# A change to a kernel

A Trainium2 kernel in Tile. Each change is traced through the code before it is run; then its result is given, and at the end why.

## The inputs

From the reference program:

~~~python
D_MODEL = 1024
BATCH = 1
SEQ = 256
DEPTH = 2
CTX_LEN = 256
GRID_W = 64
D_FF = 2816
N_MOD = 9
EPS = 1e-6
D_MIX = 1024
F_GROUPS = 4
F_GROUP_DIM = 64
F_W = F_GROUPS * F_GROUP_DIM
CONV_HEADS = 4
CONV_HEAD_DIM = 64
CONV_W = CONV_HEADS * CONV_HEAD_DIM
CONV_K = 3
MLA_HEADS = 8
QK_NOPE = 64
QK_ROPE = 32
V_DIM = 64
Q_LORA = 384
KV_LORA = 256
MLA_OUT = MLA_HEADS * V_DIM
ROPE_BASE = 10000.0
AXIS_ROPE = QK_ROPE // 2
Q_BLOCK = 128
ATTN_SCALE = (QK_NOPE + QK_ROPE) ** -0.5
OFF_F = 0
OFF_CB = OFF_F + F_W
OFF_CC = OFF_CB + CONV_W
OFF_CX = OFF_CC + CONV_W
OFF_Q = OFF_CX + CONV_W
OFF_KV = OFF_Q + Q_LORA
OFF_KR = OFF_KV + KV_LORA
IN_COLS = OFF_KR + QK_ROPE
kernel_name = "hybrid_fourier_conv_mla_macaron_dit"
_drawn_inputs = setup_inputs
def setup_inputs(seed: int = 0) -> dict:
    key = jax.random.key(seed)
    ks = jax.random.split(key, 24)
    L, D = DEPTH, D_MODEL
    def nrm(k, shape, scale):
        return jax.random.normal(k, shape, jnp.float32) * scale
    def gain(k, shape):
        return 1.0 + 0.02 * jax.random.normal(k, shape, jnp.float32)
    return {
        "x": nrm(ks[0], (BATCH, SEQ, D), 1.0),
        "c": nrm(ks[1], (BATCH, D), 1.0),
        "ctx": nrm(ks[2], (BATCH, CTX_LEN, D), 1.0),
        "c_ctx": nrm(ks[3], (D,), 1.0),
        "w_mod": nrm(ks[4], (L, D, N_MOD * D), 0.5 * D ** -0.5),
        "b_mod": nrm(ks[5], (L, N_MOD * D), 0.02),
        "ffn1_norm": gain(ks[6], (L, D)),
        "ffn1_w_in": nrm(ks[7], (L, D, 2 * D_FF), D ** -0.5),
        "ffn1_w_out": nrm(ks[8], (L, D_FF, D), D_FF ** -0.5),
        "mix_norm": gain(ks[9], (L, D)),
        "w_in": nrm(ks[10], (L, D, IN_COLS), D ** -0.5),
        "conv_w": nrm(ks[11], (L, CONV_K, CONV_W), CONV_K ** -0.5),
        "q_norm": gain(ks[12], (L, Q_LORA)),
        "w_uq": nrm(ks[13], (L, Q_LORA, MLA_HEADS * (QK_NOPE + QK_ROPE)), Q_LORA ** -0.5),
        "kv_norm": gain(ks[14], (L, KV_LORA)),
        "w_ukv": nrm(ks[15], (L, KV_LORA, MLA_HEADS * (QK_NOPE + V_DIM)), KV_LORA ** -0.5),
        "w_out": nrm(ks[16], (L, D_MIX, D), D_MIX ** -0.5),
        "ffn2_norm": gain(ks[17], (L, D)),
        "ffn2_w_in": nrm(ks[18], (L, D, 2 * D_FF), D ** -0.5),
        "ffn2_w_out": nrm(ks[19], (L, D_FF, D), D_FF ** -0.5),
        "final_norm": gain(ks[20], (D,)),
    }
def setup_inputs(seed=0):
    import zlib
    import numpy as np
    out = dict(_drawn_inputs(seed))
    spreads = {}
    factors = {'ctx': 3.698,
     'ffn1_norm': 8.0,
     'mix_norm': 5.768,
     'q_norm': 41.082,
     'kv_norm': 48.456,
     'ffn2_norm': 45.338,
     'final_norm': 8.786}
    for name, (base, spread) in spreads.items():
        noise = np.random.default_rng([zlib.crc32(name.encode()), seed]).standard_normal(out[name].shape)
        drawn = base * np.exp(spread * noise) if base else spread * noise
        out[name] = __import__('jax').numpy.asarray(drawn.astype(out[name].dtype))
    for name, factor in factors.items():
        out[name] = (out[name] * factor).astype(out[name].dtype)
    return out
~~~

## The kernel

This version passes the check below.

~~~python
from contextlib import ExitStack
import numpy as np
import concourse.bass as bass
import concourse.tile as tile
from concourse import mybir
F32 = mybir.dt.float32
F32R = mybir.dt.float32r
I32 = mybir.dt.int32
AF = mybir.ActivationFunctionType
ALU = mybir.AluOpType
AX = mybir.AxisListType
PSUM = bass.MemoryType.PSUM
P = 128
D = 1024
NT = 256
DEPTH = 2
D_FF = 2816
NJ = D_FF // P
KD = D // P
HEADS = 8
NOPE, ROPE, VD = 64, 32, 64
Q_LORA, KV_LORA = 384, 256
KQ, KKV = Q_LORA // P, KV_LORA // P
GRID_W = 64
EPS = 1e-6
SCALE = (NOPE + ROPE) ** -0.5
THIRDS = ((0, 8), (8, 15), (15, 22))
NSV = 107
SV_B, SV_F1, SV_MX, SV_F2, SV_Q, SV_KV, SV_CONV = 0, 72, 80, 88, 96, 99, 101
HALVES = ((0, 256), (256, 512))
R2 = 60
STG = 3
NST = 2
def emit(ctx, tc, io):
    nc = tc.nc
    pe, dve, act, pool, sp = nc.tensor, nc.vector, nc.scalar, nc.gpsimd, nc.sync
    cpool = ctx.enter_context(tc.tile_pool(name="cpool", bufs=1))
    sbp = ctx.enter_context(tc.tile_pool(name="sbp", bufs=1))
    psp = ctx.enter_context(tc.tile_pool(name="psp", bufs=1, space=PSUM))
    cnt = [0]
    def nm(s):
        cnt[0] += 1
        return f"{s}{cnt[0]}"
    def r2(dt=F32R, w=512):
        return sbp.tile([P, w], dt, tag="r2", bufs=R2, name=nm("r"))
    def r1():
        return sbp.tile([P, 256], F32, tag="r1", bufs=8, name=nm("h"))
    def hl(n):
        if n <= 256:
            t = r2()
            return t[:, :256], t[:, 256:512]
        return r2(), r2()
    def small(shape, dt=F32):
        return sbp.tile(shape, dt, tag="sm", bufs=32, name=nm("s"), padded_shape=[P, 2])
    def mmps():
        return psp.tile([P, 512], F32, tag="mm", bufs=6, name=nm("p"))
    def auxps():
        return psp.tile([P, 512], F32, tag="aux", bufs=1, name=nm("x"))
    X = [cpool.tile([P, 512], F32, name=f"X{k}", tag=f"X{k}") for k in range(KD)]
    sv = cpool.tile([P, DEPTH, NSV], F32, name="sv")
    fng = cpool.tile([P, KD], F32, name="fng")
    cT = cpool.tile([P, KD, 2], F32, name="cT")
    ident = cpool.tile([P, P], F32, name="ident")
    m4 = cpool.tile([P, P], F32, name="m4")
    qmask = cpool.tile([P, 2], F32, name="qmask")
    ones = cpool.tile([P, 1], F32, name="ones")
    sp.dma_start(out=cT, in_=io["cT"])
    sp.dma_start(out=sv, in_=io["sv"])
    sp.dma_start(out=ident, in_=io["ident"])
    for k in range(KD):
        sp.dma_start(out=X[k], in_=io["xT"][:, k])
    sp.dma_start(out=m4, in_=io["m4"])
    sp.dma_start(out=qmask, in_=io["qmask"])
    sp.dma_start(out=fng, in_=io["fng"])
    dve.memset(ones, 1.0)
    sc = cpool.tile([P, KD, 32], F32, name="sc")
    dve.memset(sc, 0.0)
    act.activation(sc[:, :, 0:2], cT, AF.Silu)
    modc = [cpool.tile([P, 2, 72], F32, name=f"modc{l}", tag=f"modc{l}") for l in range(DEPTH)]
    Gs = [[cpool.tile([P, 2, KD], F32, name=f"G{l}{i}", tag=f"G{l}{i}") for i in range(3)] for l in range(DEPTH)]
    hg = [[cpool.tile([P, 2, KD], F32, name=f"hg{l}{i}", tag=f"hg{l}{i}") for i in range(3)] for l in range(DEPTH)]
    def load(src, w):
        t = sbp.tile([P, 2048], F32, tag="raw", bufs=3, name=nm("w"))
        sp.dma_start(out=t[:, :w], in_=src)
        return t
    def split(raw, o, w):
        h = sbp.tile([P, 1024], F32R, tag="wh", bufs=4, name=nm("wh"))
        l = sbp.tile([P, 1024], F32R, tag="wl", bufs=4, name=nm("wl"))
        act.copy(h[:, :w], raw[:, o:o + w])
        dve.tensor_tensor(out=l[:, :w], in0=raw[:, o:o + w], in1=h[:, :w].bitcast(F32), op=ALU.subtract)
        return h, l
    def load_split(src, widths):
        raw = load(src, sum(widths))
        out, o = [], 0
        for w in widths:
            out.append(split(raw, o, w))
            o += w
        return out
    def mm3(ps, w, x, start, stop):
        (wh, wl), (xh, xl) = w, x
        pe.matmul(ps, wh, xh, start=start, stop=False)
        pe.matmul(ps, wh, xl, start=False, stop=False)
        pe.matmul(ps, wl, xh, start=False, stop=stop)
    def wsl(u, k, n=P):
        return u[0][:, k * n:(k + 1) * n], u[1][:, k * n:(k + 1) * n]
    def xsl(t, a, b):
        return t[0][:, a:b], t[1][:, a:b]
    def acc_mm(ps, unit, xs, a, b, koff=0, n=P):
        nk = len(xs)
        for k in range(nk):
            mm3(ps, wsl(unit, koff + k, n), xsl(xs[k], a, b), k == 0, k == nk - 1)
    def hl_from(src, h, l):
        act.copy(h, src)
        dve.tensor_tensor(out=l, in0=src, in1=h.bitcast(F32), op=ALU.subtract)
    def mod_cols(l, c0, n, view):
        for v in range(2):
            dve.tensor_tensor(out=modc[l][:, v, c0:c0 + n], in0=view(v),
                              in1=sv[:, l, SV_B + c0:SV_B + c0 + n], op=ALU.add)
    def mod_G(l, i, k0=0, k1=KD):
        for v in range(2):
            c0 = (3 * i + 1) * 8
            g0 = (SV_F1, SV_MX, SV_F2)[i]
            dve.scalar_tensor_tensor(
                out=Gs[l][i][:, v, k0:k1], in0=modc[l][:, v, c0 + k0:c0 + k1], scalar=1.0,
                in1=sv[:, l, g0 + k0:g0 + k1], op0=ALU.add, op1=ALU.mult)
    def mod_gate(l, i):
        dve.tensor_scalar(hg[l][i], modc[l][:, :, (3 * i + 2) * 8:(3 * i + 3) * 8],
                          1.0 if i == 1 else 0.5, None, op0=ALU.mult)
    def mod_group(l, g):
        nch = 4 if g < 4 else 2
        np_ = nch * 32
        ps = psp.tile([P, 512], F32, tag="mod", bufs=1, name=nm("m"))
        for k in range(KD):
            raw = load(io["wmod"][l, g, k] if g < 4 else io["wmod4"][l, k], nch * 512)
            for j in range(nch):
                pe.matmul(ps[32 * j:32 * j + 32, :], sc[:, k], raw[:, j * 512:(j + 1) * 512],
                          start=(k == 0), stop=(k == KD - 1), tile_position=(0, 32 * j))
            if k < KD - 1:
                yield
        row = r2(F32)
        act.copy(row[:np_], ps[:np_])
        pt = auxps()
        for b in range(4):
            pe.transpose(pt[:, b * np_:(b + 1) * np_], row[:np_, b * P:(b + 1) * P], ident[:np_, :np_])
        src = pt[:, :4 * np_].rearrange("p (b j e) -> p j b e", b=4, e=32)
        for v in range(2):
            c0, n = g * 16, 4 * nch
            dve.tensor_tensor(out=modc[l][:, v, c0:c0 + n].rearrange("p (j b) -> p j b", b=4),
                              in0=src[:, :, :, v],
                              in1=sv[:, l, SV_B + c0:SV_B + c0 + n].rearrange("p (j b) -> p j b", b=4),
                              op=ALU.add)
        if g == 0:
            mod_G(l, 0)
        if g == 1:
            mod_gate(l, 0)
        if g == 2:
            mod_G(l, 1)
            mod_gate(l, 1)
        if g == 3:
            mod_G(l, 2)
        if g == 4:
            mod_gate(l, 2)
        yield
    def mod_first(q):
        ps = psp.tile([P, 512], F32, tag="mod", bufs=1, name=nm("m"))
        for hf in range(2):
            raw = load(io["wmod0"][q, hf], 2048)
            for j in range(4):
                pe.matmul(ps[32 * j:32 * j + 32, :], sc[:, hf * 4 + j], raw[:, j * 512:(j + 1) * 512],
                          start=(hf == 0), stop=(hf == 1), tile_position=(0, 32 * j))
        row = r2(F32)
        act.copy(row, ps)
        pt = auxps()
        for b in range(4):
            pe.transpose(pt[:, b * P:(b + 1) * P], row[:, b * P:(b + 1) * P], ident)
        red = sbp.tile([P, 4, 2], F32, tag="red", bufs=2, name=nm("e"))
        dve.tensor_reduce(out=red, in_=pt.rearrange("p (b j e) -> p b e j", b=4, e=32)[:, :, 0:2, :],
                          axis=AX.X, op=ALU.add)
        for w in range(2):
            for v in range(2):
                c0 = w * 8 + 2 * q
                dve.tensor_tensor(out=modc[0][:, v, c0:c0 + 2], in0=red[:, 2 * w:2 * w + 2, v],
                                  in1=sv[:, 0, SV_B + c0:SV_B + c0 + 2], op=ALU.add)
        mod_G(0, 0, 2 * q, 2 * q + 2)
    def mod_stream():
        for l in range(DEPTH):
            for g in range(1 if l == 0 else 0, 5):
                for k, _ in enumerate(mod_group(l, g)):
                    yield l * 5 + g if k == KD - 1 else -1
    mods = mod_stream()
    mod_done = [0]
    def mod_step():
        r = next(mods, None)
        if r is not None and r >= 0:
            mod_done[0] = r
    def mod_until(l, g):
        while mod_done[0] < l * 5 + g:
            mod_step()
    class Stats:
        def __init__(self):
            self.acc = {}
        def add(self, t, s):
            a, b = HALVES[s]
            if s not in self.acc:
                self.acc[s] = r1()
                act.activation(self.acc[s], t[:, a:b], AF.Square)
            else:
                sq = r1()
                act.activation(sq, t[:, a:b], AF.Square)
                dve.tensor_tensor(out=self.acc[s], in0=self.acc[s], in1=sq, op=ALU.add)
        def rb(self, s, n, alloc=auxps):
            acc = self.acc.pop(s)
            ps = alloc()
            for tt in range(2):
                pe.matmul(ps[:, tt:tt + 1], acc[:, tt * P:(tt + 1) * P], ones, start=True, stop=True)
            v = small([P, 2])
            dve.tensor_scalar(v, ps[:, 0:2], 1.0 / n, EPS, op0=ALU.mult, op1=ALU.add)
            ih = small([P, 2], I32)
            dve.tensor_scalar(ih, v.bitcast(I32), 1, None, op0=ALU.logical_shift_right)
            y = small([P, 2])
            dve.tensor_scalar(y.bitcast(I32), ih, -1, 0x5F3759DF, op0=ALU.mult, op1=ALU.add)
            for _ in range(3):
                t1 = small([P, 2])
                dve.scalar_tensor_tensor(out=t1, in0=y, scalar=-0.5, in1=y, op0=ALU.mult, op1=ALU.mult)
                t2 = small([P, 2])
                dve.tensor_tensor(out=t2, in0=t1, in1=v, op=ALU.mult)
                y2 = small([P, 2])
                dve.scalar_tensor_tensor(out=y2, in0=t2, scalar=1.5, in1=y, op0=ALU.add, op1=ALU.mult)
                y = y2
            rb = ps[:, P:P + 256]
            for tt in range(2):
                pe.matmul(rb[:, tt * P:(tt + 1) * P], y[:, tt:tt + 1].to_broadcast([P, P]), ident,
                          start=True, stop=True)
            return rb
    def modulate(st, l, i, s, h):
        a, b = HALVES[s]
        rb = st.rb(s, D)
        for k in range(KD):
            t = r1()
            dve.scalar_tensor_tensor(out=t, in0=X[k][:, a:b], scalar=Gs[l][i][:, s, k:k + 1],
                                     in1=rb, op0=ALU.mult, op1=ALU.mult)
            sh = modc[l][:, s, 3 * i * 8 + k:3 * i * 8 + k + 1]
            act.activation(h[k][0][:, a:b], t, AF.Identity, bias=sh)
            dve.scalar_tensor_tensor(out=h[k][1][:, a:b], in0=t, scalar=sh,
                                     in1=h[k][0][:, a:b].bitcast(F32), op0=ALU.add, op1=ALU.subtract)
    def gain_norm(st, src, goff, l, s, out, n):
        a, b = HALVES[s]
        rb = st.rb(s, n, mmps)
        for k, t0 in enumerate(src):
            t = r1()
            dve.scalar_tensor_tensor(out=t, in0=t0[:, a:b], scalar=sv[:, l, goff + k:goff + k + 1],
                                     in1=rb, op0=ALU.mult, op1=ALU.mult)
            hl_from(t, out[k][0][:, a:b], out[k][1][:, a:b])
    def new_h():
        return [hl(512) for _ in range(KD)]
    def update(ps, pa, m, s, gate, st):
        a, b = HALVES[s]
        dve.scalar_tensor_tensor(out=X[m][:, a:b], in0=ps[:, pa:pa + 256], scalar=gate[:, s, m:m + 1],
                                 in1=X[m][:, a:b], op0=ALU.mult, op1=ALU.add)
        if st is not None:
            st.add(X[m], s)
    def proj_out(unit, xs, gate, st, ss, stagger):
        lead = 8 - stagger if len(ss) == 2 else 8
        w = {}
        for m in range(lead):
            ps = mmps()
            u, ko = unit(m)
            acc_mm(ps[:, :256 * len(ss)], u, xs, 0, 256 * len(ss), ko)
            for s in ss:
                update(ps, 256 * s, m, s, gate, st)
        for m in range(lead, 8):
            w[m] = unit(m)
        for s in ss:
            a, b = HALVES[s]
            for m in range(lead, 8):
                ps = mmps()
                acc_mm(ps[:, :256], w[m][0], xs, a, b, w[m][1])
                update(ps, 0, m, s, gate, st)
    def unit_cache(src, nk, per, step=None):
        got = {}
        def unit(m):
            i = m // per
            if i not in got:
                if step is not None:
                    step()
                us = load_split(src(i // 2), [per * nk * P] * 2)
                got[i // 2 * 2], got[i // 2 * 2 + 1] = us
            return got[i], (m % per) * nk
        return unit
    def ffn(l, i, st, ss, want, stagger, nstag):
        win = io["f1in" if i == 0 else "f2in"]
        wo = io["f1out" if i == 0 else "f2out"]
        n = 256 * len(ss)
        h = new_h() if n == 512 else [hl(256) for _ in range(KD)]
        acts = [None] * NJ
        if len(ss) == 1:
            nstag = 0
        def gu(j, a, b, u):
            pg, pu = mmps(), mmps()
            acc_mm(pg[:, :b - a], u[0], h, a, b)
            acc_mm(pu[:, :b - a], u[1], h, a, b)
            sg, av = r2(F32), r2(F32)
            act.activation(sg[:, :b - a], pg[:, :b - a], AF.Silu)
            dve.tensor_tensor(out=av[:, :b - a], in0=sg[:, :b - a], in1=pu[:, :b - a], op=ALU.mult)
            hl_from(av[:, :b - a], acts[j][0][:, a:b], acts[j][1][:, a:b])
        def out_third(t, last):
            k0, k1 = THIRDS[t]
            if t == 0:
                mod_until(l, 1 if i == 0 else 4)
            unit = unit_cache(lambda mp: wo[t][l, mp], k1 - k0, 1)
            proj_out(unit, [acts[k] for k in range(k0, k1)], hg[l][i], want if last else None, ss,
                     stagger if last else 0)
        for s in ss:
            modulate(st, l, i, s, h)
        us = {}
        for j in range(nstag):
            us[j] = load_split(win[l, j], [1024, 1024])
            acts[j] = hl(n)
        for s in ss:
            for j in range(nstag):
                gu(j, *HALVES[s], us[j])
        done = 0
        for j in range(nstag):
            mod_step()
        for j in range(nstag, NJ):
            u = load_split(win[l, j], [1024, 1024])
            acts[j] = hl(n)
            gu(j, 0, n, u)
            mod_step()
            if done < 2 and j == THIRDS[done][1]:
                out_third(done, False)
                done += 1
        out_third(2, True)
    def mix(l, st, want, stagger):
        last = l == DEPTH - 1
        ss = (0, 1)
        qs = (0,) if last else (0, 1)
        nq = 256 * len(qs)
        h = new_h()
        for s in ss:
            modulate(st, l, 1, s, h)
        wtile_ = unit_cache(lambda i: io["win"][l, i], KD, 1)
        def wtile(t):
            return wtile_(t)[0]
        def wmm(t, n):
            ps = mmps()
            acc_mm(ps[:, :n], wtile(t), h, 0, n)
            return ps
        lat = [r2(F32) for _ in range(KQ + KKV)]
        stq, stkv = Stats(), Stats()
        first = 2
        pss = {}
        for s in ss:
            a, b = HALVES[s]
            for t in range(first):
                pss[t, s] = mmps()
                acc_mm(pss[t, s][:, :256], wtile(t), h, a, b)
                act.copy(lat[t][:, a:b], pss[t, s][:, :256])
                (stkv if t < KKV else stq).add(lat[t], s)
        for t in range(first, KQ + KKV):
            nn = 512 if t < KKV else nq
            ps = wmm(t, nn)
            act.copy(lat[t][:, :nn], ps[:, :nn])
            for s in ss if t < KKV else qs:
                (stkv if t < KKV else stq).add(lat[t], s)
        ta = r2(F32)
        sp.dma_start(out=ta, in_=io["ropek"])
        ps = wmm(5, 512)
        ka = r2(F32)
        dve.tensor_tensor(out=ka, in0=ps, in1=ta, op=ALU.mult)
        hkv = [(r2(), r2()) for _ in range(KKV)]
        for s in ss:
            gain_norm(stkv, lat[:KKV], SV_KV, l, s, hkv, KV_LORA)
        hq = [hl(nq) for _ in range(KQ)]
        for s in qs:
            gain_norm(stq, lat[KKV:], SV_Q, l, s, hq, Q_LORA)
        psk = mmps()
        pe.matmul(psk, m4, ka, start=True, stop=True)
        kset = []
        for _ in range(2):
            e, o = (r2(), r2()), (r2(), r2())
            hl_from(psk[64:128], e[0][64:128], e[1][64:128])
            hl_from(psk[0:64], o[0][0:64], o[1][0:64])
            kset.append((e, o))
        mixed = {}
        fh = []
        for t in (6, 7):
            ps = wmm(t, nq)
            f = hl(nq)
            hl_from(ps[:, :nq], f[0][:, :nq], f[1][:, :nq])
            fh.append(f)
        gcs, uu = [], []
        for t in (8, 9):
            ps = wmm(t, nq)
            g = r2(F32)
            act.copy(g[:, :nq], ps[:, :nq])
            gcs.append(g)
        for t in (10, 11):
            ps = wmm(t, nq)
            u = r2(F32)
            dve.tensor_tensor(out=u[:, :nq], in0=gcs[t - 10][:, :nq], in1=ps[:, :nq], op=ALU.mult)
            uu.append(u)
        for t in (12, 13):
            c = t - 12
            u = uu[c]
            cw = [sv[:, l, SV_CONV + k * 2 + c:SV_CONV + k * 2 + c + 1] for k in range(3)]
            y = r2(F32)
            dve.tensor_scalar(y[:, :nq], u[:, :nq], cw[1], None, op0=ALU.mult)
            for s in qs:
                a, b = HALVES[s]
                dve.scalar_tensor_tensor(out=y[:, a + 1:b], in0=u[:, a:b - 1], scalar=cw[0],
                                         in1=y[:, a + 1:b], op0=ALU.mult, op1=ALU.add)
                dve.scalar_tensor_tensor(out=y[:, a:b - 1], in0=u[:, a + 1:b], scalar=cw[2],
                                         in1=y[:, a:b - 1], op0=ALU.mult, op1=ALU.add)
            ps = wmm(t, nq)
            yv = r2(F32)
            dve.tensor_tensor(out=yv[:, :nq], in0=y[:, :nq], in1=ps[:, :nq], op=ALU.mult)
            cv = hl(nq)
            hl_from(yv[:, :nq], cv[0][:, :nq], cv[1][:, :nq])
            mixed[2 + c] = cv
        d64, csn = load_split(io["dft"], [256, 1024])
        ys = {}
        for s in qs:
            for tt in range(2):
                ps = mmps()
                c0 = s * 256 + tt * P
                for ft in range(2):
                    mm3(ps[:, ft * 256:(ft + 1) * 256], xsl(fh[ft], c0, c0 + P), xsl(d64, 0, 256), True, True)
                y = (r2(), r2())
                hl_from(ps, y[0], y[1])
                ys[s, tt] = y
        for ft in range(2):
            mixed[ft] = hl(nq)
        for s in qs:
            a, b = HALVES[s]
            for ft in range(2):
                ps = mmps()
                for i, (tt, cs) in enumerate(((0, 0), (0, 1), (1, 0), (1, 1))):
                    o = ft * 256 + cs * P
                    c = (tt * 2 + cs) * 256
                    mm3(ps[:, :256], xsl(ys[s, tt], o, o + P), xsl(csn, c, c + 256), i == 0, i == 3)
                hl_from(ps[:, :256], mixed[ft][0][:, a:b], mixed[ft][1][:, a:b])
        proj_out(unit_cache(lambda i: io["wout"][l, 0, i], 4, 2), [mixed[k] for k in range(4)], hg[l][1], None, qs, 0)
        wk, wv = load_split(io["wukv"][l], [1024, 1024])
        vv = []
        for kt in range(4):
            ps = mmps()
            for k in range(KKV):
                mm3(ps, xsl(hkv[k], kt * P, (kt + 1) * P), wsl(wv, k, 512), k == 0, k == KKV - 1)
            v = (r2(), r2())
            hl_from(ps, v[0], v[1])
            vv.append(v)
        tab = r2(F32)
        sp.dma_start(out=tab, in_=io["ropeq"])
        att = []
        for pr in range(HEADS // 2):
            ps = mmps()
            acc_mm(ps, wk, hkv, 0, 512, koff=pr * KKV)
            ke, ko = kset[pr % 2]
            hl_from(ps[0:64], ke[0][0:64], ke[1][0:64])
            hl_from(ps[64:128], ko[0][64:128], ko[1][64:128])
            if pr % 2 == 0:
                wqs = load_split(io["wuq"][l, pr // 2], [2 * KQ * P] * 2)
            wq = wqs[pr % 2]
            m = hl(nq)
            att.append(m)
            for e in range(2):
                kk = (ke, ko)[e]
                ps = mmps()
                acc_mm(ps[:, :nq], wq, hq, 0, nq, koff=e * KQ)
                qf = r2(F32)
                dve.tensor_tensor(out=qf[:, :256], in0=ps[:, :256], in1=tab[:, e * 256:(e + 1) * 256], op=ALU.mult)
                if nq > 256:
                    dve.tensor_scalar(qf[:, 256:], ps[:, 256:], qmask[:, e:e + 1], None, op0=ALU.mult)
                q = hl(nq)
                hl_from(qf[:, :nq], q[0][:, :nq], q[1][:, :nq])
                for s in qs:
                    k0 = 0 if s == 0 else 256
                    nk = 512 - k0
                    nkt = nk // P
                    a, b = HALVES[s]
                    pn = []
                    for qt in range(2):
                        c0 = a + qt * P
                        ps = mmps()
                        mm3(ps[:, :nk], xsl(q, c0, c0 + P), xsl(kk, k0, 512), True, True)
                        mx = small([P, 1])
                        dve.tensor_reduce(out=mx, in_=ps[:, :nk], axis=AX.X, op=ALU.max)
                        nb = small([P, 1])
                        dve.tensor_scalar(nb, mx, -SCALE, None, op0=ALU.mult)
                        ex = r2(F32)
                        sm = small([P, 1])
                        act.activation(ex[:, :nk], ps[:, :nk], AF.Exp, bias=nb, scale=SCALE, accum_out=sm)
                        rs = small([P, 1])
                        dve.reciprocal(out=rs, in_=sm)
                        pool.tensor_scalar(ex[:, :nk], ex[:, :nk], rs, 1.0, op0=ALU.mult, op1=ALU.mult)
                        pn.append(ex)
                    pts = []
                    for bk in range(nkt // 2):
                        pt = mmps()
                        for kt in range(2):
                            for qt in range(2):
                                o = kt * 256 + qt * P
                                pe.transpose(pt[:, o:o + P], pn[qt][:, (bk * 2 + kt) * P:(bk * 2 + kt + 1) * P], ident)
                        t = (r2(), r2())
                        hl_from(pt, t[0], t[1])
                        pts.append(t)
                    po = mmps()
                    for kt in range(nkt):
                        mm3(po[:, :256], xsl(vv[k0 // P + kt], pr * P, (pr + 1) * P),
                            xsl(pts[kt // 2], (kt % 2) * 256, (kt % 2) * 256 + 256), kt == 0, kt == nkt - 1)
                    r0 = e * 64
                    hl_from(po[r0:r0 + 64, :256], m[0][r0:r0 + 64, a:b], m[1][r0:r0 + 64, a:b])
        proj_out(unit_cache(lambda i: io["wout"][l, 1, i], 4, 2), att, hg[l][1], want, qs, stagger)
    st = Stats()
    for k in range(KD):
        for s in range(2):
            st.add(X[k], s)
    for q in range(4):
        mod_first(q)
    for l in range(DEPTH):
        last = l == DEPTH - 1
        st2 = Stats()
        mod_until(l, 0)
        ffn(l, 0, st, (0, 1), st2, STG, 0 if l == 0 else NST)
        st = Stats()
        mod_until(l, 2)
        mix(l, st2, st, STG)
        st2 = Stats()
        mod_until(l, 3)
        ffn(l, 2, st, (0,) if last else (0, 1), st2, STG, NST)
        st = st2
    rb = st.rb(0, D)
    for k in range(KD):
        o = r1()
        dve.scalar_tensor_tensor(out=o, in0=X[k][:, :256], scalar=fng[:, k:k + 1], in1=rb,
                                 op0=ALU.mult, op1=ALU.mult)
        sp.dma_start(out=io["out"][k], in_=o)
def _constants():
    f = np.float32
    ident = np.eye(P, dtype=f)
    r = np.arange(P)
    m4 = ((r[:, None] < 64) & (r[:, None] % 32 == r[None, :] % 32)).astype(f)
    rows = NT // GRID_W
    inv = f(1.0) / (f(10000.0) ** (np.arange(0, 16, 2, dtype=f) / f(16)))
    row = np.repeat(np.arange(rows), GRID_W).astype(f)
    col = np.tile(np.arange(GRID_W), rows).astype(f)
    ang = np.stack([row[:, None] * inv, col[:, None] * inv], axis=1).astype(f)
    cos, sin = np.cos(ang).astype(f), np.sin(ang).astype(f)
    cr, sr = np.zeros((32, NT), f), np.zeros((32, NT), f)
    for a in range(2):
        for hf in range(2):
            for i in range(8):
                cr[a * 16 + hf * 8 + i] = cos[:, a, i]
                sr[a * 16 + hf * 8 + i] = -sin[:, a, i] if hf == 0 else sin[:, a, i]
    o32, z32, o64 = np.ones((32, NT), f), np.zeros((32, NT), f), np.ones((64, NT), f)
    ropek = np.concatenate([np.concatenate([cr, sr, cr, sr]), np.concatenate([o32, z32, o32, z32])], 1)
    ropeq = np.concatenate([np.concatenate([o64, cr, sr]), np.concatenate([cr, sr, o64])], 1)
    e1, e0 = np.ones(32, f), np.zeros(32, f)
    qmask = np.stack([np.concatenate([e1, e1, e1, e0]), np.concatenate([e1, e0, e1, e1])], 1)
    k64 = np.arange(64)
    a64 = 2 * np.pi * ((k64[:, None] * k64[None]) % 64) / 64
    c64, s64 = np.cos(a64), np.sin(a64)
    z = np.zeros((64, 64))
    d64 = np.concatenate([np.block([[c64, z], [z, c64]]), np.block([[s64, z], [z, s64]])], 1)
    t = np.arange(NT)
    an = 2 * np.pi * ((t[:, None] * t[None]) % NT) / NT
    cn, sn = np.cos(an) / 128, -np.sin(an) / 128
    csn = np.stack([cn.reshape(2, P, NT), sn.reshape(2, P, NT)], 2)
    csn = csn.transpose(1, 0, 2, 3).reshape(P, 1024)
    dft = np.concatenate([d64, csn], 1).astype(f)
    return dict(ident=ident, m4=m4, ropek=np.ascontiguousarray(ropek), ropeq=ropeq, qmask=qmask, dft=dft)
def _layout(v):
    c = np.ascontiguousarray
    L = DEPTH
    out = {}
    xt = np.concatenate([v["x"][0], v["ctx"][0]], 0).T
    out["xT"] = c(xt.reshape(KD, P, 512).transpose(1, 0, 2))
    out["cT"] = c(np.stack([v["c"][0], v["c_ctx"]], 1).reshape(KD, P, 2).transpose(1, 0, 2))
    col = lambda a: a.reshape(L, -1, P)
    sv = np.concatenate([col(v["b_mod"]), col(v["ffn1_norm"]), col(v["mix_norm"]), col(v["ffn2_norm"]),
                         col(v["q_norm"]), col(v["kv_norm"]), col(v["conv_w"])], 1)
    out["sv"] = c(sv.transpose(2, 0, 1))
    out["fng"] = c(v["final_norm"].reshape(KD, P).T)
    wm = v["w_mod"].reshape(L, KD, P, 9 * D)
    out["wmod"] = c(wm[..., :8192].reshape(L, KD, P, 4, 2048).transpose(0, 3, 1, 2, 4))
    out["wmod4"] = c(wm[..., 8192:])
    w0 = wm[0][..., :2048].reshape(2, 4, P, 2, 4, 256)
    out["wmod0"] = c(w0.transpose(4, 0, 2, 1, 3, 5).reshape(4, 2, P, 2048))
    for i in (1, 2):
        out[f"f{i}in"] = c(v[f"ffn{i}_w_in"].reshape(L, KD, P, 2, NJ, P).transpose(0, 4, 2, 3, 1, 5)
                           .reshape(L, NJ, P, 2048))
        wo = v[f"ffn{i}_w_out"].reshape(L, NJ, P, 4, 2, P)
        for t, (a, b) in enumerate(THIRDS):
            out[f"f{i}out{t}"] = c(wo[:, a:b].transpose(0, 3, 2, 4, 1, 5).reshape(L, 4, P, 2 * (b - a) * P))
    rot = np.concatenate([np.arange(16 * a + 8 * (1 - h), 16 * a + 8 * (1 - h) + 8) for a in range(2) for h in range(2)])
    kr = 1664 + np.arange(32)
    krt = 1664 + rot
    cols = np.concatenate([1408 + np.arange(256), 1024 + np.arange(384), kr, krt, kr, krt, np.arange(256),
                           512 + np.arange(512), 256 + np.arange(256)])
    win = v["w_in"][:, :, cols].reshape(L, KD, P, 7, 2, P)
    out["win"] = c(win.transpose(0, 3, 2, 4, 1, 5).reshape(L, 7, P, 2048))
    qc = []
    for h in range(HEADS):
        n, r = h * 96 + np.arange(64), h * 96 + 64 + np.arange(32)
        rt = h * 96 + 64 + rot
        qc.append(np.concatenate([n, r, rt] if h % 2 == 0 else [r, rt, n]))
    wq = v["w_uq"][:, :, np.concatenate(qc)].reshape(L, KQ, P, 4, 2, P)
    wq = wq.transpose(0, 3, 2, 4, 1, 5).reshape(L, 2, 2, P, 2 * KQ * P)
    out["wuq"] = c(wq.transpose(0, 1, 3, 2, 4).reshape(L, 2, P, 4 * KQ * P))
    wk = v["w_ukv"].reshape(L, KKV, P, HEADS, 2, 64)
    uk = wk[..., 0, :].reshape(L, KKV, P, 4, P).transpose(0, 2, 3, 1, 4).reshape(L, P, 1024)
    uv = wk[..., 1, :].reshape(L, KKV, P, 512).transpose(0, 2, 1, 3).reshape(L, P, 1024)
    out["wukv"] = c(np.concatenate([uk, uv], 2))
    out["wout"] = c(v["w_out"].reshape(L, 2, 4, P, 2, 4, P).transpose(0, 1, 4, 3, 5, 2, 6).reshape(L, 2, 2, P, 2048))
    return out
def kernel(**inputs):
    import concourse.bacc as _bacc
    from concourse.bass_utils import run_bass_kernel_spmd as _run
    nc = _bacc.Bacc("TRN2", target_bir_lowering=False, num_devices=1)
    arrays = _layout({k: np.asarray(a) for k, a in inputs.items()})
    arrays.update(_constants())
    arrays = {f"in_{k}": a for k, a in arrays.items()}
    io = {k[3:]: nc.dram_tensor(k, a.shape, mybir.dt.from_np(a.dtype), kind="ExternalInput").ap()
          for k, a in arrays.items()}
    for i in (1, 2):
        io[f"f{i}out"] = [io[f"f{i}out{t}"] for t in range(3)]
    io["out"] = nc.dram_tensor("out", (KD, P, NT), F32, kind="ExternalOutput").ap()
    with tile.TileContext(nc) as tc, ExitStack() as ctx:
        emit(ctx, tc, io)
    r = _run(nc, [arrays], core_ids=[0])
    return np.ascontiguousarray(r.results[0]["out"].reshape(D, NT).T)[None]
~~~

## The check

Each version is built for the chip and then run in the instruction-level simulator with its race detector on. The run must end, and the outputs must be finite and agree with the reference within bounds. A version can fail by a data race, a semaphore race, a deadlock, NaN or inf, wrong values, a read of memory that it has not written, or a refusal by the build. The simulator fills memory that was never written with NaN and refuses most reads of bytes that still belong to an earlier tile. Tile gives a tile its slot at its first write; tiles of one tag take their slots in the order in which the code first writes them, while other ready work may be reordered; a deadlock over slots is found when the kernel is built.

## Change 1, to the kernel above

~~~diff
--- before.py
+++ after.py
@@ -31,6 +31,9 @@
 R2 = 60
 STG = 3
 NST = 2
+LAG = 2
+HP = 300
+HP2 = 300
 def emit(ctx, tc, io):
     nc = tc.nc
     pe, dve, act, pool, sp = nc.tensor, nc.vector, nc.scalar, nc.gpsimd, nc.sync
@@ -54,8 +57,8 @@
         return sbp.tile(shape, dt, tag="sm", bufs=32, name=nm("s"), padded_shape=[P, 2])
     def mmps():
         return psp.tile([P, 512], F32, tag="mm", bufs=6, name=nm("p"))
-    def auxps():
-        return psp.tile([P, 512], F32, tag="aux", bufs=1, name=nm("x"))
+    def auxps(tag="aux"):
+        return psp.tile([P, 512], F32, tag=tag, bufs=1, name=nm("x"))
     X = [cpool.tile([P, 512], F32, name=f"X{k}", tag=f"X{k}") for k in range(KD)]
     sv = cpool.tile([P, DEPTH, NSV], F32, name="sv")
     fng = cpool.tile([P, KD], F32, name="fng")
@@ -129,7 +132,7 @@
     def mod_group(l, g):
         nch = 4 if g < 4 else 2
         np_ = nch * 32
-        ps = psp.tile([P, 512], F32, tag="mod", bufs=1, name=nm("m"))
+        ps = auxps("mod")
         for k in range(KD):
             raw = load(io["wmod"][l, g, k] if g < 4 else io["wmod4"][l, k], nch * 512)
             for j in range(nch):
@@ -162,7 +165,7 @@
             mod_gate(l, 2)
         yield
     def mod_first(q):
-        ps = psp.tile([P, 512], F32, tag="mod", bufs=1, name=nm("m"))
+        ps = auxps("mod")
         for hf in range(2):
             raw = load(io["wmod0"][q, hf], 2048)
             for j in range(4):
@@ -188,11 +191,15 @@
                 for k, _ in enumerate(mod_group(l, g)):
                     yield l * 5 + g if k == KD - 1 else -1
     mods = mod_stream()
-    mod_done = [0]
+    mod_done, mod_open = [0], [False]
     def mod_step():
         r = next(mods, None)
-        if r is not None and r >= 0:
-            mod_done[0] = r
+        if r is not None:
+            mod_open[0] = r < 0
+            mod_done[0] = max(r, mod_done[0])
+    def mod_close():
+        while mod_open[0]:
+            mod_step()
     def mod_until(l, g):
         while mod_done[0] < l * 5 + g:
             mod_step()
@@ -233,6 +240,9 @@
                           start=True, stop=True)
             return rb
     def modulate(st, l, i, s, h):
+        with tc.high_priority(offset=HP):
+            modulate_(st, l, i, s, h)
+    def modulate_(st, l, i, s, h):
         a, b = HALVES[s]
         rb = st.rb(s, D)
         for k in range(KD):
@@ -243,7 +253,10 @@
             act.activation(h[k][0][:, a:b], t, AF.Identity, bias=sh)
             dve.scalar_tensor_tensor(out=h[k][1][:, a:b], in0=t, scalar=sh,
                                      in1=h[k][0][:, a:b].bitcast(F32), op0=ALU.add, op1=ALU.subtract)
-    def gain_norm(st, src, goff, l, s, out, n):
+    def gain_norm(*args):
+        with tc.high_priority(offset=HP2):
+            gain_norm_(*args)
+    def gain_norm_(st, src, goff, l, s, out, n):
         a, b = HALVES[s]
         rb = st.rb(s, n, mmps)
         for k, t0 in enumerate(src):
@@ -329,6 +342,7 @@
             mod_step()
             if done < 2 and j == THIRDS[done][1]:
                 out_third(done, False)
+                mod_step()
                 done += 1
         out_third(2, True)
     def mix(l, st, want, stagger):
@@ -452,65 +466,83 @@
             vv.append(v)
         tab = r2(F32)
         sp.dma_start(out=tab, in_=io["ropeq"])
-        att = []
-        for pr in range(HEADS // 2):
-            ps = mmps()
-            acc_mm(ps, wk, hkv, 0, 512, koff=pr * KKV)
-            ke, ko = kset[pr % 2]
-            hl_from(ps[0:64], ke[0][0:64], ke[1][0:64])
-            hl_from(ps[64:128], ko[0][64:128], ko[1][64:128])
-            if pr % 2 == 0:
-                wqs = load_split(io["wuq"][l, pr // 2], [2 * KQ * P] * 2)
-            wq = wqs[pr % 2]
-            m = hl(nq)
-            att.append(m)
-            for e in range(2):
-                kk = (ke, ko)[e]
+        att, wqs, qk = [], {}, {}
+        def prep(pr, e):
+            if e == 0:
+                ps = auxps("mod")
+                acc_mm(ps, wk, hkv, 0, 512, koff=pr * KKV)
+                ke, ko = kset[pr % 2]
+                hl_from(ps[0:64], ke[0][0:64], ke[1][0:64])
+                hl_from(ps[64:128], ko[0][64:128], ko[1][64:128])
+                if pr % 2 == 0:
+                    wqs[pr], wqs[pr + 1] = load_split(io["wuq"][l, pr // 2], [2 * KQ * P] * 2)
+                att.append(hl(nq))
+            ps = auxps("mod")
+            acc_mm(ps[:, :nq], wqs[pr], hq, 0, nq, koff=e * KQ)
+            qf = r2(F32)
+            dve.tensor_tensor(out=qf[:, :256], in0=ps[:, :256], in1=tab[:, e * 256:(e + 1) * 256], op=ALU.mult)
+            if nq > 256:
+                dve.tensor_scalar(qf[:, 256:], ps[:, 256:], qmask[:, e:e + 1], None, op0=ALU.mult)
+            q = hl(nq)
+            hl_from(qf[:, :nq], q[0][:, :nq], q[1][:, :nq])
+            qk[pr, e] = q, kset[pr % 2][e]
+        def scores(pr, e, s):
+            q, kk = qk[pr, e]
+            k0, a = s * 256, s * 256
+            nk = 512 - k0
+            pn = []
+            for qt in range(2):
+                c0 = a + qt * P
                 ps = mmps()
-                acc_mm(ps[:, :nq], wq, hq, 0, nq, koff=e * KQ)
-                qf = r2(F32)
-                dve.tensor_tensor(out=qf[:, :256], in0=ps[:, :256], in1=tab[:, e * 256:(e + 1) * 256], op=ALU.mult)
-                if nq > 256:
-                    dve.tensor_scalar(qf[:, 256:], ps[:, 256:], qmask[:, e:e + 1], None, op0=ALU.mult)
-                q = hl(nq)
-                hl_from(qf[:, :nq], q[0][:, :nq], q[1][:, :nq])
-                for s in qs:
-                    k0 = 0 if s == 0 else 256
-                    nk = 512 - k0
-                    nkt = nk // P
-                    a, b = HALVES[s]
-                    pn = []
+                mm3(ps[:, :nk], xsl(q, c0, c0 + P), xsl(kk, k0, 512), True, True)
+                mx = small([P, 1])
+                dve.tensor_reduce(out=mx, in_=ps[:, :nk], axis=AX.X, op=ALU.max)
+                nb = small([P, 1])
+                dve.tensor_scalar(nb, mx, -SCALE, None, op0=ALU.mult)
+                ex = r2(F32)
+                sm = small([P, 1])
+                act.activation(ex[:, :nk], ps[:, :nk], AF.Exp, bias=nb, scale=SCALE, accum_out=sm)
+                rs = small([P, 1])
+                dve.reciprocal(out=rs, in_=sm)
+                pool.tensor_scalar(ex[:, :nk], ex[:, :nk], rs, 1.0, op0=ALU.mult, op1=ALU.mult)
+                pn.append(ex)
+            return pn
+        def turn(s, pn):
+            pts = []
+            for bk in range(1 if s else 2):
+                pt = mmps()
+                for kt in range(2):
                     for qt in range(2):
-                        c0 = a + qt * P
-                        ps = mmps()
-                        mm3(ps[:, :nk], xsl(q, c0, c0 + P), xsl(kk, k0, 512), True, True)
-                        mx = small([P, 1])
-                        dve.tensor_reduce(out=mx, in_=ps[:, :nk], axis=AX.X, op=ALU.max)
-                        nb = small([P, 1])
-                        dve.tensor_scalar(nb, mx, -SCALE, None, op0=ALU.mult)
-                        ex = r2(F32)
-                        sm = small([P, 1])
-                        act.activation(ex[:, :nk], ps[:, :nk], AF.Exp, bias=nb, scale=SCALE, accum_out=sm)
-                        rs = small([P, 1])
-                        dve.reciprocal(out=rs, in_=sm)
-                        pool.tensor_scalar(ex[:, :nk], ex[:, :nk], rs, 1.0, op0=ALU.mult, op1=ALU.mult)
-                        pn.append(ex)
-                    pts = []
-                    for bk in range(nkt // 2):
-                        pt = mmps()
-                        for kt in range(2):
-                            for qt in range(2):
-                                o = kt * 256 + qt * P
-                                pe.transpose(pt[:, o:o + P], pn[qt][:, (bk * 2 + kt) * P:(bk * 2 + kt + 1) * P], ident)
-                        t = (r2(), r2())
-                        hl_from(pt, t[0], t[1])
-                        pts.append(t)
-                    po = mmps()
-                    for kt in range(nkt):
-                        mm3(po[:, :256], xsl(vv[k0 // P + kt], pr * P, (pr + 1) * P),
-                            xsl(pts[kt // 2], (kt % 2) * 256, (kt % 2) * 256 + 256), kt == 0, kt == nkt - 1)
-                    r0 = e * 64
-                    hl_from(po[r0:r0 + 64, :256], m[0][r0:r0 + 64, a:b], m[1][r0:r0 + 64, a:b])
+                        o = kt * 256 + qt * P
+                        pe.transpose(pt[:, o:o + P], pn[qt][:, (bk * 2 + kt) * P:(bk * 2 + kt + 1) * P], ident)
+                t = (r2(), r2())
+                hl_from(pt, t[0], t[1])
+                pts.append(t)
+            return pts
+        def values(pr, e, s, pts):
+            a, b = HALVES[s]
+            kt0 = 2 * s
+            po = auxps()
+            for kt in range(kt0, 4):
+                i = kt - kt0
+                mm3(po[:, :256], xsl(vv[kt], pr * P, (pr + 1) * P),
+                    xsl(pts[i // 2], (i % 2) * 256, (i % 2) * 256 + 256), kt == kt0, kt == 3)
+            r0, m = e * 64, att[pr]
+            hl_from(po[r0:r0 + 64, :256], m[0][r0:r0 + 64, a:b], m[1][r0:r0 + 64, a:b])
+        heads = [(pr, e) for pr in range(HEADS // 2) for e in range(2)]
+        units = [(pr, e, s) for pr, e in heads for s in qs]
+        pns, ptss = {}, {}
+        prep(*heads[0])
+        nu = len(units)
+        for i in range(nu + LAG + 1):
+            if i < nu:
+                if i % len(qs) == 0 and i // len(qs) + 1 < HEADS:
+                    prep(*heads[i // len(qs) + 1])
+                pns[i] = scores(*units[i])
+            if 0 <= i - LAG < nu:
+                ptss[i - LAG] = turn(units[i - LAG][2], pns.pop(i - LAG))
+            if 0 <= i - LAG - 1 < nu:
+                values(*units[i - LAG - 1], ptss.pop(i - LAG - 1))
         proj_out(unit_cache(lambda i: io["wout"][l, 1, i], 4, 2), att, hg[l][1], want, qs, stagger)
     st = Stats()
     for k in range(KD):
@@ -525,6 +557,7 @@
         ffn(l, 0, st, (0, 1), st2, STG, 0 if l == 0 else NST)
         st = Stats()
         mod_until(l, 2)
+        mod_close()
         mix(l, st2, st, STG)
         st2 = Stats()
         mod_until(l, 3)
~~~

### Trace

1. The hunks, in order.
   - Constants `LAG = 2`, `HP = 300` and `HP2 = 300` are added.
   - `auxps` takes a tag. `mod_group` and `mod_first` obtain their bank through `auxps("mod")`.
   - `mod_step` keeps `mod_open`, and `mod_close` is new.
   - `modulate` and `gain_norm` are wrapped in `tc.high_priority`.
   - One more `mod_step()` follows each of the first two `out_third` calls.
   - The attention loop becomes `prep`, `scores`, `turn` and `values`, run as a pipeline. Tags touched are mm, aux, mod, r2, sm, wh, wl and raw.
   - `mod_close()` stands before `mix`.

2. PSUM space. The tags are mm with 6 buffers, aux with 1 and mod with 1, each [128, 512] fp32 = 2 KiB = one bank. That makes 8 banks, and the Trainium skill's PSUM page gives 8 per partition. `auxps("mod")` has the shape, dtype and bufs of the removed call, so the total does not move.

3. Can `prep` ask for the mod bank while a half-finished `mod_group` holds it? That group keeps `ps` across seven yields. If it stayed open during `mix`, its later matmuls would come after `prep` in code, and so would their `raw` loads, which take their slots in code order; the single slot might then never be released.
   - A group has 7 yields inside `if k < KD - 1` and one at the end, so 8 steps. `mod_stream` gives -1 for the first seven and `l*5+g` for the eighth.
   - `mod_open[0] = r < 0` is therefore True after steps 1 to 7 and False after step 8.
   - First ffn: nstag 0, 22 steps in the loop plus 2 extra = 24 steps, that is g = 1, 2, 3 of layer 0, all closed. At j = 8 nine steps have run, so `mod_until(0, 1)` returns at once.
   - Third-stage ffn of layer 0: 2 + 20 + 2 = 24 steps, covering (0,4), (1,0) and (1,1). `mod_until(0, 4)` is met after 9.
   - Layer 1 ffn1: 24 steps, covering (1,2), (1,3) and (1,4). The stream is then used up.
   - On None neither variable changes. The last value was not negative, so `mod_open` is False and `mod_close` ends.
   No group is open at either `mix`, and `mix` contains no `mod_step`. The bank is free for `prep`.

4. `mod_done[0] = max(r, mod_done[0])`: with r = -1 the old value stays; r otherwise only rises. The gates and G columns are written before use: `mod_until(0, 2)` finds 3, `mod_until(0, 3)` finds 3, `mod_until(1, 0)` finds 6, `mod_until(1, 2)` finds 9.

5. The pipeline indices, layer 0: qs = (0, 1), 8 heads, nu = 16, i from 0 to 18.
   - i = 0: `prep(0,0)` ran before the loop, then `prep(0,1)`, then `scores(0,0,0)`.
   - i = 2: `prep(1,0)`, scores of (0,1,0), `turn` of unit 0.
   - i = 3: scores 3, turn 1, values 0.
   - i = 14: 14 // 2 + 1 = 8, not below 8, so no prep.
   - i = 18: only values 15.
   Each `pns` and `ptss` entry is created before its pop. Layer 1: nu = 8, prep on i = 0 to 6, last value at i = 10.

6. Is a K tile overwritten before its scores are traced? `prep(2,0)` rewrites `kset[0]`. It is called at i = 6, whose own head is (1,1). The readers of `kset[0]` for pair 0 are units 0 to 3, traced by i = 3. Unit 6 reads `kset[1][1]`. Rope rows `e[64:128]` and `o[0:64]` are left alone, since `prep` writes the other halves. The reads precede the rewrite in code, so the tracked WAR dependency holds the right data.

7. `att[pr]` is appended in `prep(pr, 0)`, ahead of any values of that pair. Values for e = 0 write rows 0 to 63 and e = 1 rows 64 to 127, over both column halves. At nq = 256, `hl` gives two halves of one tile, and the writes at `a:b` = 0:256 stay inside each view. All 128 rows are written before `proj_out`.

8. Half indices. For s = 1, `k0` = 256, nk = 256, and one transposed tile. `values` takes kt = 2, 3, i = 0, 1, from `pts[0]` columns 0 and 256. For s = 0, kt = 0 to 3 uses `pts[0]` and `pts[1]`. The start flag falls on `kt == kt0` and stop on 3. These are the former `vv[k0 // P + kt]` operands.

9. Do the r2 slots run out? Live at a late trip of layer 0: hkv 4, hq 6, kset 8, vv 8, tab 1, att 8 = 35. Add q for two heads (4), qf 1, exponentials of three units (6), and pts of two units (at most 4 + 2 = 6). The sum is 52, below R2 = 60. No first write needs a slot released only by a later instruction.

10. Smaller rings.
   - sm: `scores` makes 8 tiles per unit, all consumed in that function; 32 slots.
   - wh and wl: wk stays live to `prep(3,0)`, plus two wuq tiles. `load_split` in `prep(2,0)` needs two more of 4, and `wqs[0]`, `wqs[1]` had their last use in `prep(1,1)`, earlier in code.
   - mod: inside `prep(pr,0)` the second `auxps("mod")` waits on `hl_from` of the first, already traced.
   - aux: `po` is read by its own `hl_from` before the next `values`.
   - mm: neither `scores` nor `turn` leaves a bank whose reader lies beyond the next allocation's code.

11. High priority. It reorders ready instructions in `modulate_` and `gain_norm_`. Could the hoist take the aux bank or an r1 slot ahead of older users and lock up? First writes of one tag keep code order, and the hoisted instructions still wait for recorded dependencies: `acc`, X, Gs, modc. No generator is advanced inside the `with`, so it cannot leak. `gain_norm(*args)` passes its seven arguments unchanged.

12. Engine legality. `values` and `prep` read PSUM with act and dve only; the pool operation stays on SBUF `ex`. The Trainium skill bars GpSimd from PSUM, and nothing new goes there. Transposes and matmuls keep their operands.

13. Weighing. No fault was met. The riskiest new access is the mod bank shared between the suspended modulation stream and `prep`; `while mod_open[0]:` before `mix`, with the 24-step counts, closes it. The next risk is r2 pressure, at 52 of 60. The residue is the priority hoist in the builder. The forecast is a pass.

Verdict before the run: it passes the check (chance of passing: 87 in 100).

### Result

The version passed the check.

## Why change 1 passed

A near version deadlocked:

~~~text
DeadlockException: Deadlock detected!
Tile w1128_5369 (needed by I-5370, InstDMACopy from kernel.py::85) is waiting for a slot of tag 'raw' of pool 'sbp' (bufs=3); all of that tag's slots are held by w1092_5145, w1109_5237, w878_4456.
Tile x757_4080 (needed by I-4081, InstMatmult from kernel.py::102) is waiting for a slot of tag 'mod' of pool 'psp' (bufs=1); all of that tag's slots are held by x364_2171.
Tile wh881_4462 (needed by I-4464, InstTensorCopy from kernel.py::90) is waiting for a slot of tag 'wh' of pool 'sbp' (bufs=4); all of that tag's slots are held by wh740_4026, wh759_4093, wh761_4097, wh879_4458.
[cut]
~~~

From that version to this one:

~~~diff
--- before.py
+++ after.py
@@ -33,4 +33,6 @@
 NST = 2
 LAG = 2
+HP = 300
+HP2 = 300
 def emit(ctx, tc, io):
     nc = tc.nc
@@ -190,9 +192,13 @@
                     yield l * 5 + g if k == KD - 1 else -1
     mods = mod_stream()
-    mod_done = [0]
+    mod_done, mod_open = [0], [False]
     def mod_step():
         r = next(mods, None)
-        if r is not None and r >= 0:
-            mod_done[0] = r
+        if r is not None:
+            mod_open[0] = r < 0
+            mod_done[0] = max(r, mod_done[0])
+    def mod_close():
+        while mod_open[0]:
+            mod_step()
     def mod_until(l, g):
         while mod_done[0] < l * 5 + g:
@@ -235,4 +241,7 @@
             return rb
     def modulate(st, l, i, s, h):
+        with tc.high_priority(offset=HP):
+            modulate_(st, l, i, s, h)
+    def modulate_(st, l, i, s, h):
         a, b = HALVES[s]
         rb = st.rb(s, D)
@@ -245,5 +254,8 @@
             dve.scalar_tensor_tensor(out=h[k][1][:, a:b], in0=t, scalar=sh,
                                      in1=h[k][0][:, a:b].bitcast(F32), op0=ALU.add, op1=ALU.subtract)
-    def gain_norm(st, src, goff, l, s, out, n):
+    def gain_norm(*args):
+        with tc.high_priority(offset=HP2):
+            gain_norm_(*args)
+    def gain_norm_(st, src, goff, l, s, out, n):
         a, b = HALVES[s]
         rb = st.rb(s, n, mmps)
@@ -331,4 +343,5 @@
             if done < 2 and j == THIRDS[done][1]:
                 out_third(done, False)
+                mod_step()
                 done += 1
         out_third(2, True)
@@ -545,4 +558,5 @@
         st = Stats()
         mod_until(l, 2)
+        mod_close()
         mix(l, st2, st, STG)
         st2 = Stats()
~~~

The weak place is the single `mod` bank. `mod_group` holds its `ps` through seven yields, and `prep` now asks for the same tag with `auxps("mod")`.

In the near version the first `ffn` made 22 calls of `mod_step`. That is two groups of 8 steps and 6 steps of (0, 3). `mod_until(l, 2)` was already met, so `mix` began with that group open. Its remaining matmuls come later in code than `prep`, while `prep` needs its slot.

The message fits. `x757_4080`, needed by an `InstMatmult`, waits for tag `mod`, which `x364_2171` holds. Counting the calls of `nm` up to that point gives 364 for the bank of group (0, 3), so `x364_2171` is that bank. From `wh740` (the `wk` tile) the count gives 757 for the first bank of `prep`, and `wh759` and `wh761` follow it as the first `wuq` tiles. The `raw` and `wh` waits are likely part of the same jam.

Here the extra `mod_step()` after each of two `out_third` calls gives 24 steps, exactly three groups, in each of the first three `ffn` calls; the fourth finds the stream used up. With these counts `mod_close()` before `mix` makes no trip; it would close an open group if the counts changed.

The deciding rule, shown by the message: a one-buffer slot must be releasable by work that does not itself wait, directly or through other slots, for the next tile's first write.

On a chip. No chip run of this version is shown, and a pass in the simulator leaves that open.

The trace in hindsight. The forecast was right. Step 3 decided it, by asking whether a suspended group holds the bank and counting 8 steps per group and 24 per `ffn`.

Step 10 is slightly false: "`wqs[0]`, `wqs[1]` had their last use in `prep(1,1)`". `wqs[0]` is last read in `prep(0,1)`, and only `wqs[1]` in `prep(1,1)`. Both precede `prep(2,0)`, so the conclusion stands.

Step 13 credits `while mod_open[0]:` together with the counts. The counts alone suffice, since that loop runs zero times. A version with `mod_close` and without the extra steps was not run.

The pass settles the r2 doubt of step 9, whose 52 of 60 recounts correctly, and the small rings of step 10, for the checker.

To carry over. When a change lets new code use a one-buffer PSUM tag that a Python generator also holds across yields, count the generator's steps up to that code and check that no group is still open there.
